# A change to a kernel

A Trainium2 kernel in raw Bass. Each change is traced through the code before it is run; then its result is given, and at the end why.

## The inputs

From the reference program:

~~~python
D_MODEL = 1024
BATCH = 1
SEQ = 1024
DEPTH = 1
DEC_BATCH = 8
DEC_SEQ = 1
PAST_LEN = 8192
PAGE_SIZE = 128
D_MIX = 2 * D_MODEL
D_LRU = D_MIX // 2
D_SSD = D_MIX - D_LRU
LRU_HEADS = 16
LRU_BS = D_LRU // LRU_HEADS
LRU_C = 8.0
SSD_HEAD_DIM = 64
SSD_HEADS = D_SSD // SSD_HEAD_DIM
SSD_GROUPS = 2
SSD_STATE = 128
SSD_CHUNK = 128
D_XBC = D_SSD + 2 * SSD_GROUPS * SSD_STATE
CONV_W = 4
D_FF = 256 * ((8 * D_MODEL // 3 + 255) // 256)
D_IN = 2 * D_LRU + D_SSD + D_XBC + SSD_HEADS
EPS = 1e-6
kernel_name = "hymba_rglru_ssd_macaron_step"
~~~

The reference program's inputs, by name, type and shape:

~~~text
x_prompt: float32 [1, 1024, 1024]
x_sample: float32 [8, 1, 1024]
state_lru_conv: float32 [1, 8, 3, 1024]
state_lru_h: float32 [1, 8, 1024]
state_ssd_conv: float32 [1, 8, 3, 1536]
state_ssd_h: float32 [1, 8, 16, 64, 128]
ffn1_norm: float32 [1, 1024]
ffn1_w_gate: float32 [1, 1024, 2816]
ffn1_w_up: float32 [1, 1024, 2816]
ffn1_w_down: float32 [1, 2816, 1024]
mix_norm: float32 [1, 1024]
w_in: float32 [1, 1024, 4624]
lru_conv_w: float32 [1, 4, 1024]
lru_conv_b: float32 [1, 1024]
lru_gate_a_w: float32 [1, 16, 64, 64]
lru_gate_a_b: float32 [1, 1024]
lru_gate_x_w: float32 [1, 16, 64, 64]
lru_gate_x_b: float32 [1, 1024]
lru_lambda: float32 [1, 1024]
lru_out_norm: float32 [1, 1024]
ssd_conv_w: float32 [1, 4, 1536]
ssd_conv_b: float32 [1, 1536]
ssd_dt_bias: float32 [1, 16]
ssd_a_log: float32 [1, 16]
ssd_d: float32 [1, 16]
ssd_norm: float32 [1, 1024]
w_out: float32 [1, 2048, 1024]
ffn2_norm: float32 [1, 1024]
ffn2_w_gate: float32 [1, 1024, 2816]
ffn2_w_up: float32 [1, 1024, 2816]
ffn2_w_down: float32 [1, 2816, 1024]
final_norm: float32 [1024]
~~~

## The kernel

This version passes the check below. Parts that the changes do not touch are left out, as marked.

~~~python
from contextlib import ExitStack
import concourse.bass as bass
from concourse import mybir
F32 = mybir.dt.float32
F32R = mybir.dt.float32r
ALU = mybir.AluOpType
ACT = mybir.ActivationFunctionType
AX_X = mybir.AxisListType.X
P = 128
PROMPT, DEC = 1024, 8
T = PROMPT + DEC
CHUNKS = 3
CH = T // CHUNKS
DM, DFF = 1024, 2816
KT = DM // P
FT = DFF // P
HEADS, HD, GROUPS, NST = 16, 64, 2, 128
GH = HEADS // GROUPS
QC = 128
NCH = PROMPT // QC
XT = 12
TAPS = 4
HIST = TAPS - 1
# ... lines 24 to 26 left out
LAST = len(FFN_BLOCKS) - 1
WHOLE = 2
BEHIND = 3
HT, QT = T // 2, T // 4
NG = FT - 2
# ... lines 32 to 38 left out
    return 6 * q + ORDER.index(name)
def stage_of(j):
    return (j % 6, j // 6) if j < 8 else (j % 2, 2 + (j - 8) // 2)
V_FFN1, V_MIX, V_FFN2, V_FINAL, V_LRU, V_SSD, V_D = (KT * n for n in range(7))
V_COLS = 7 * KT
PAR_TAP, PAR_BIAS, PAR_GA, PAR_GX, PAR_LAM, PAR_NEG = 0, 4, 5, 6, 7, 8
PARS = 9
CT = XT + KT
TOK = NCH + 1
# ... lines 48 to 54 stand in the diff
    def __init__(self, sem, base):
        self.sem, self.base = sem, base
    def past(self, n):
        return self.sem, self.base + n
class Plan:
    def __init__(self):
        self.units, self.at = {}, {}
        self.taken = [0, 0]
    def unit(self, name, src, nk):
        self.units[name] = (len(self.units), src, nk)
    def take(self, name, s):
        self.at[name] = (s, self.taken[s])
# ... lines 67 to 69 left out
def cut(x):
    return x.rearrange("p (c t) -> p c t", c=CHUNKS)
def halves(x):
    return x.rearrange("p (c t) -> p c t", c=2)
def make_plan(d):
    p = Plan()
    for tag, gate_up, down in (("1", d.gate_up1, d.down1), ("2", d.gate_up2, d.down2)):
# ... lines 77 to 92 left out
        for b, (first, n) in enumerate(FFN_BLOCKS):
            for m in range(KT):
                p.unit(("d" + tag, b, m), down[m, :, first * P:(first + n) * P], n)
    def ffn(tag, s):
        for b, (first, n) in enumerate(FFN_BLOCKS):
            for m in range(WHOLE if tag == "2" and b == LAST else KT):
# ... lines 99 to 134 left out
def build(nc, ins, outs):
# ... lines 136 to 146 left out
    with ExitStack() as ctx:
# ... lines 148 to 157 left out
        def at(name, tile, shape, dt=F32, skip=0):
            return nc.alloc_sbuf_tensor_at(name, [P, *shape], dt, offset=base + tile * TB + 4 * skip)
        rstd = sb("rstd", [P, T])
        vecs, ones, eps = sb("vecs", [P, V_COLS]), sb("ones", [P, P]), sb("eps", [P, 1])
        ident, tri, later = sb("ident", [P, P]), sb("tri", [P, P]), sb("later", [P, P])
# ... lines 163 to 167 left out
        dt_tok, a_tok = sb("dt_tok", [P, TOK, HEADS]), sb("a_tok", [P, TOK, HEADS])
        cdec = sb("cdec", [P, NCH, HEADS])
# ... lines 170 to 172 left out
        turned = sb("turned", [P, TOK])
        small = sb("small", [P, 3, DEC])
        dtw, pick = sb("dtw", [P, KT, 2 * HEADS], F32R), sb("pick", [P, HEADS])
        banks = ctx.enter_context(nc.psum_tensor("banks", [P, 8, 512], F32))
        set0, set1, pair = banks[:, 0:3, :], banks[:, 3:6, :], banks[:, 6:8, :]
        sets = (set0, set1)
        twos = [banks[:, n:n + 2, 0:QT] for n in (0, 2, 4, 6)]
        def whole(name):
            return sets[AT[name][0]][:, 0:CHUNKS, 0:CH]
# ... lines 182 to 184 left out
        def ffn_tiles(f, tag, x, tt, bb, gate, up, raw, op, sums, stage, late):
# ... lines 186 to 207 left out
        f1.tot = at("total1", Y + 15, [T])
        f1.c = [at(f"square1_{n}", Y + k, [T]) for n, k in enumerate((16, 12, 13))]
        m1 = Names()
        m1.tot = at("total_mix", XB + 2, [T])
        m1.c = [at(f"square_mix{n}", XB + k, [T]) for n, k in enumerate((3, 6))]
# ... lines 213 to 220 left out
        dt_rows = at("dt_rows", Y, [TOK * QC])
        soft = [at(f"soft{n}", Y + 4, [TOK * HEADS], skip=160 * n) for n in range(4)]
        bc_rows = at("bc_rows", Y + 5, [4 * P])
        state = [at(f"state{n}", Y + 14 + n, [DEC, P]) for n in range(4)]
        upd = [at(f"state_add{n}", Y + k, [DEC, P]) for n, k in enumerate((11, 7))]
        z_early = [at(f"early_z{n}", Y + 5 - n, [T]) for n in range(EARLY)]
        z_back = [at(f"z_back{n}", XB + 3 - n, [T]) for n in range(EARLY)]
        b_dec = [at(f"b_dec{g}", Y + k, [DEC, P]) for g, k in enumerate((8, 9))]
        c_dec = [at(f"c_dec{g}", Y + k, [DEC, P]) for g, k in enumerate((6, 10))]
        segr = at("seg_terms", Y, [HEADS, QC])
        segr_hi = at("seg_high", Y, [HEADS, QC], F32R)
        segr_lo = [at(f"seg_low{g}", Y + 2 + g, [GH, QC], F32R) for g in range(GROUPS)]
        lmat = [at(f"lmat{g}", Y + 2 + g, [GH, QC]) for g in range(GROUPS)]
        e2 = at("e2", Y + 4, [KT, QC])
# ... lines 235 to 238 left out
        cb = at("cb", Y + 8, [GROUPS, QC], skip=256)
        gates = at("gates", Y + 8, [P], skip=512)
        gates2 = at("gates2", Y + 8, [P], skip=768)
        gate_a, gate_x, decay = (at(n, Y + 9 + k, [T]) for k, n in enumerate(("gate_a", "gate_x", "decay")))
        lraw = gelu = [at("lru_even", Y + 12, [T]), at("lru_odd", Y + 14, [T])]
        lacc = at("lru_conv", Y + 13, [T])
        sq, sqn, tl = (at(n, Y + 15 + k, [T]) for k, n in enumerate(("power", "square", "total_lru")))
        zt, t0, t1 = (at(n, XB + k, [T]) for k, n in enumerate(("silu_z", "total_s0", "total_s1")))
# ... lines 247 to 251 left out
        f2 = Names()
        ffn_tiles(f2, "2", XB + 4, R0, Y, ((XB + 1, XB + 2), (XB + 6, XB + 11)), (XB + 3, Y + 16), (XB + 9, XB + 10), (XB + 4, XB + 5), XB + 7,
                  (Y + 17, XB), [(R0, R0 + 2), (R0 + 4, R0 + 6)])
        f2.tot = at("total3", XB, [T])
        f2.c = f2.u
        n_last = FFN_BLOCKS[LAST][1]
        down_at = [(R0 + 8, R0 + 10), (R0 + 12, R0 + 14)] + [(Y + 4 * k + 2, Y + 4 * k + 3) for k in range(4)]
        dw_hi = {m: at(f"down_hi{m}", a, [n_last * P], F32R) for m, (a, b) in enumerate(down_at, WHOLE)}
        dw_lo = {m: at(f"down_lo{m}", b, [n_last * P], F32R) for m, (a, b) in enumerate(down_at, WHOLE)}
# ... lines 261 to 263 left out
        f2.n_at, f2.n_end = pair, banks[:, 2, :]
        f2.g_at, f2.u_at = (whole_set[:, :, 0:CH] for whole_set in (sets[s], sets[1 - s]))
# ... lines 266 to 272 left out
        NORMS = ("ffn1", "mix", "lru", "ssd0", "ssd1", "ffn2", "final")
        squared, added, summed = ({n: sem(f"{n}_{w}") for n in NORMS} for w in ("squared", "added", "summed"))
# ... lines 275 to 279 left out
        f1.mix_ready, f2.mix_ready = counted("mixes_made", 4)
        f1.mix_hi, f2.mix_hi = counted("mixes_high", 4)
        f1.mix_lo, f2.mix_lo = counted("mixes_split", 4)
        f1.rooted, f2.rooted = counted("root_taken", 3)
        f1.taken, f2.taken = counted("plain_taken", 4)
        f1.t_first, f2.t_first = counted("mix_first", 4)
        f1.sums_ready, f2.sums_ready = counted("weight_sums", NG)
        f1.op_high, f2.op_high = counted("operand_high", 7 * NG)
        f1.op_ready, f2.op_ready = counted("operand_split", 7 * NG)
        f1.done, f2.done = counted("products", 7 * NG)
        f1.copied, f2.copied = counted("parts_copied", NG)
        f1.ev, f2.ev = counted("products_read", 6 * NG)
        f1.scaled, f2.scaled = counted("scaled", NG + 1)
        f1.silu, f2.silu = counted("silu_taken", pairs)
        f1.h_ready, f2.h_ready = counted("hidden_ready", pairs)
        f1.h_stored, f2.h_stored = counted("hidden_stored", 32 * pairs)
        f1.hid_hi, f2.hid_hi = counted("hidden_high", FT)
        f1.hidden, f2.hidden = counted("hidden_split", FT)
        f1.raw_landed, f2.raw_landed = zip(*(counted(f"raw_landed{n}", 16 * (NG // 2 + 1)) for n in range(4)))
        f1.stage_landed, f2.stage_landed = zip(*(counted(f"stage_landed{n}", 16 * (FT - 4) // 2) for n in range(2)))
# ... lines 300 to 311 left out
        gained = sem("final_gain")
        t_hi_done, t_split = sem("ssd_total_high"), sem("ssd_total_split")
        y_done_final, y_stored = sem("y_rows_ready"), sem("y_stored")
        piece_done, piece_read, root_taken = sem("piece_products_done"), sem("piece_read"), sem("piece_root_taken")
# ... lines 316 to 331 left out
        skip_ready = sem("skip_ready")
        gate_small = sem("gate_small")
        gates_landed, gate_products, gate_read = sem("gates_landed"), sem("gate_products"), sem("gate_read")
        decays, power, root_sem, gelu_done, mixed_ready, mixed_stored = (
            sem(n) for n in ("decays_ready", "power_ready", "root_ready", "gelu_ready", "mixed_ready", "mixed_stored"))
        mixed_landed, scanned = sem("mixed_landed"), sem("scanned")
        z_silu, gated, z_landed = (sem(n) for n in ("z_silu", "gated", "z_landed"))
        z_stored = [sem(f"z_stored{n}") for n in range(EARLY)]
        NH, NOPS = FT, 7 * NG
# ... lines 341 to 346 stand in the diff
                if u >= 2:
                    sp.wait_ge(split, u - 1)
                sp.dma_start(w_raw[u % 2][:, 0:nk * P], src).then_inc(landed[u % 2], 16)
            def x_tile(k):
                sp.dma_start(f1.x[:, k, :], d.xt[:, k, :]).then_inc(x_landed[k], 16)
            sp.dma_start(vecs[:], d.vecs).then_inc(vecs_landed, 16)
            first = plan.units["g1", 0][1]
            second = plan.units["u1", 0][1]
            sp.dma_start(w_raw[0][:, 0:SIDE], first[:, 0:SIDE]).then_inc(half_landed[0], 16)
# ... lines 356 to 359 left out
            sp.dma_start(w_raw[0][:, SIDE:], first[:, SIDE:]).then_inc(landed[0], 16)
# ... lines 361 to 382 left out
            def load_hidden(f, j):
                if j >= 6:
                    sp.wait_ge(*f.hidden.past(j - 5 if j < 8 else j - 1))
                n, _ = stage_of(j)
# ... lines 387 to 467 left out
            for q in range(XT):
# ... lines 469 to 471 left out
                if q == 4:
                    sp.wait_ge(x_stored, 16 * KT)
                    sp.wait_ge(summed["mix"], 1)
# ... lines 475 to 508 left out
            sp.wait_ge(state_read, 2 * NCH)
# ... lines 510 to 546 left out
            for c, here in enumerate(PIECES):
                for k in range(0, KT, 2):
                    sp.wait_ge(y_done_final, (c * KT + k) // 2 + 1)
                    sp.dma_start(d.y_out[:, k:k + 2, here], f2.x[:, k:k + 2, here]).then_inc(y_stored, 16)
            sp.wait_ge(y_stored, 16 * CHUNKS * KT // 2)
# ... lines 552 to 555 left out
        def gpsimd(pool):
# ... lines 557 to 562 left out
            def split_unit(name):
                u, _, nk = plan.units[name]
# ... lines 565 to 587 left out
            pool.affine_select(out=later[:], in_=later[:], compare_op=ALU.is_gt, fill=0.0, base=0,
                               pattern=[[-1, QC]], channel_multiplier=1).then_inc(consts, 1)
# ... lines 590 to 594 left out
            def ffn(f, skip=0):
# ... lines 596 to 602 left out
                for b, (first, n) in enumerate(FFN_BLOCKS):
                    for m in range(WHOLE if tag == "2" and b == LAST else KT):
                        if b == 0 and m < 2:
                            last = 2 * (m + 1) + 1
                            pool.wait_ge(*f.done.past(max(o for o in range(NOPS) if o % RING in (last - 1, last)) + 1))
                        split_unit(("d" + tag, b, m))
            def split_resident(m):
                u, _, nk = plan.units["d2", LAST, m]
                n = nk * P
                pool.wait_ge(used, U(("d2", 0 if m < WHOLE + 2 else 1, KT - 1)) + 1)
# ... lines 613 to 618 left out
            def first_seg_terms():
                pool.wait_ge(dt_ready, 1)
                pool.tensor_tensor(segr[:], tri[:].unsqueeze(1).broadcast_to([P, HEADS, QC]),
                                   a_tok[:, 0, :].unsqueeze(2).broadcast_to([P, HEADS, QC]), ALU.mult).then_inc(segr_ready, 1)
            for q in range(XT):
                split_unit(("xbc", q))
                if q == 1:
                    pool.memset(dt_rows[:, T:TOK * QC], 0.0).then_inc(cleared, 1)
# ... lines 627 to 631 left out
            def total(name, k, tot):
# ... lines 633 to 635 left out
                pool.tensor_tensor(tot[:], tot[:], sqn[:], ALU.add).then_inc(added[name], 1)
            for c in range(NCH):
# ... lines 638 to 645 left out
                if c < NCH - 1:
                    for g in range(GROUPS):
                        mine = a_lo[:, c + 1, g * GH:(g + 1) * GH].bitcast(F32)
                        pool.tensor_tensor(segr_lo[g][:], tri[:].unsqueeze(1).broadcast_to([P, GH, QC]),
                                           mine.unsqueeze(2).broadcast_to([P, GH, QC]), ALU.mult).then_inc(segr_low, 1)
# ... lines 651 to 669 left out
        def source(f, q, name):
            first, second = f.raw[2 * q % 4], f.raw[2 * q % 4 + 1]
# ... lines 672 to 675 left out
        def tensor(pe):
# ... lines 677 to 688 left out
            def products(name, hi, lo, hooks=None, ready=None, base=0):
                u, _, nk = plan.units[name]
# ... lines 691 to 699 left out
            def sums(name, tot, adds):
# ... lines 701 to 704 left out
                end.then_inc(summed[name], 1)
            def sums_ssd(g):
# ... lines 707 to 712 left out
                end.then_inc(summed[f"ssd{g}"], 1)
# ... lines 714 to 728 left out
            def norm_sum(f, name, adds):
                pe.wait_ge(*f.taken.past(3))
                pe.wait_ge(added[name], adds)
                for c in range(TOK):
                    rows = QC if c < NCH else DEC
                    end = pe.matmul(f.n_at[0:rows, 0, c * HEADS:(c + 1) * HEADS], f.tot[:, c * QC:c * QC + rows],
                                    ones[:, 0:HEADS], start=True, stop=True)
                end.then_inc(summed[name], 1)
            def norm_spread(f, name):
                pe.wait_ge(*f.rooted.past(2))
                for c in range(TOK):
                    rows = QC if c < NCH else DEC
# ... lines 741 to 744 left out
                end.then_inc(summed[name], 1)
# ... lines 746 to 784 left out
            def ffn(f):
                for q in range(NG):
                    group(f, q)
                for b, (first, n) in enumerate(FFN_BLOCKS):
                    for m in range(WHOLE if f.tag == "2" and b == LAST else KT):
                        if b == 0 and m == 0:
                            pe.wait_ge(*f.ev.past(read_number(NG - 1, "p3")))
                        products(("d" + f.tag, b, m), f.hh[first:first + n], f.hl[first:first + n],
                                 ready=f.hidden.sem if m == 0 else None, base=f.hidden.base + first)
# ... lines 794 to 840 left out
            def dt_unit():
                out = bank_set("dt")
                pe.wait_ge(dtw_split, 1)
                for turn in range(2):
                    for c in range(CHUNKS):
                        for g in range(4):
                            k, rows = 4 * turn + g, slice(g * 2 * HEADS, (g + 1) * 2 * HEADS)
# ... lines 848 to 858 left out
            def dt_widen():
                pe.wait_ge(dt_ready, 1)
                for h in range(HEADS):
                    for n, row in enumerate((dt_tok, a_tok)):
                        to = h // 2 * 2 + n
                        pe.matmul(pair[h % 2 * HD:(h % 2 + 1) * HD, 1, to * DEC:(to + 1) * DEC],
                                  row[0:DEC, NCH, h:h + 1].broadcast_to([DEC, HD]),
                                  ident[0:DEC, 0:DEC], start=True, stop=True)
                pe.matmul(pair[:, 1, 256:256 + P], ones[:], a_tok[:, 0:NCH, :].rearrange("p c h -> p (c h)"),
                          start=True, stop=True).then_inc(dt_wide, 1)
            def bc_turn():
                pe.wait_ge(dt_abs, 1)
                pe.wait_ge(xbc_ready, 4)
                for m in range(4):
                    end = pe.transpose(pair[0:DEC, 0, m * P:(m + 1) * P], xbc[:, m, PROMPT:T], ident[:])
                end.then_inc(bc_turned, 1)
            for q in range(XT):
                hooks = {0: {6: lambda: sums("mix", m1.tot, KT - 1)}, 3: {3: dt_turn}, 4: {6: bc_turn}, 5: {5: dt_widen}}.get(q)
# ... lines 877 to 882 left out
            def slot(c):
                here = slice(c * QC, (c + 1) * QC)
                def turn():
# ... lines 886 to 890 left out
                    for t in range(KT):
                        end = pe.transpose(set1[:, t // 4, t % 4 * P:(t % 4 + 1) * P], xbc[:, 4 + t, here], ident[:])
                    end.then_inc(x_turned, 1)
                    for g in range(GROUPS):
                        pe.transpose(set1[:, 2, g * P:(g + 1) * P], xbc[:, g, here], ident[:])
                    for g in range(GROUPS):
                        end = pe.matmul(set1[:, 2, (2 + g) * P:(3 + g) * P], xbc[:, g, here], xbc[:, 2 + g, here],
                                        start=True, stop=True)
                    end.then_inc(b_turned, 1)
                def seg(g):
# ... lines 901 to 908 left out
                    for n in range(2):
                        to, h = (set1 if g else pair)[:, n, :], g * GH + 4 * n
# ... lines 911 to 914 left out
                        for low, part in enumerate((segr_hi[:, h:h + 4, :], segr_lo[g][:, 4 * n:4 * n + 4, :])):
                            end = pe.matmul(to, later_r[:], part.rearrange("p h t -> p (h t)"),
                                            start=(low == 0), stop=(low == 1))
                    end.then_inc(seg_done, 1)
                def widen():
                    pe.wait_ge(lmat_exp, 2 * c + 1)
                    for h in range(HEADS):
                        t = h // 2
                        end = pe.matmul(pair[h % 2 * HD:(h % 2 + 1) * HD, t // 4, t % 4 * QC:(t % 4 + 1) * QC],
                                        a_tok[:, c, h:h + 1].broadcast_to([P, HD]), tri[:], start=True, stop=True)
                    end.then_inc(e2_done, 1)
                def outputs(g):
                    diag, off = (pair[:, 0, :], pair[:, 1, :]) if g else (set1[:, 2, :], set1[:, 0, :])
# ... lines 928 to 938 left out
                    for h in range(GH):
                        pe.matmul(diag[h % 2 * HD:(h % 2 + 1) * HD, h // 2 * QC:(h // 2 + 1) * QC],
                                  xdt[:, g * GH + h, :], lmat[g][:, h, :], start=True, stop=True)
                    for t in range(GH // 2 if c else 0):
                        pe.matmul(off[:, t * QC:(t + 1) * QC],
                                  ht[:, g * GH + 2 * t:g * GH + 2 * t + 2, :].rearrange("p h c -> p (h c)"),
                                  xbc[:, 2 + g, here], start=True, stop=True)
                    pe.matmul(carry, btok[:, g, :], xdd[g][:].rearrange("p h c -> p (h c)"),
                              start=True, stop=True).then_inc(y_products, 1)
                def gate():
# ... lines 949 to 953 left out
                    h0, h1 = slice(0, HD), slice(HD, P)
                    pe.matmul(set1[:, 2, 0:DEC], w[h0, :], lacc[h0, PROMPT:T], start=True, stop=True).then_inc(gate_small, 1)
                    for k in range(2):
                        tokens = slice(k * 512, (k + 1) * 512)
                        pe.matmul(pair[:, k, :], w[h1, :], lacc[h1, tokens], start=True, stop=True)
# ... lines 959 to 969 left out
            for c in range(NCH):
                slot(c)
            for t in range(EARLY, KT):
                if t == EARLY + 1:
                    pe.wait_ge(gate_read, 2 * NCH)
                hooks = {4: lambda: sums("lru", tl, KT - 1)} if t == 4 else None
# ... lines 976 to 986 left out
                        end = nine(out, u, 4 * g + k, tiles_of(s_hi), tiles_of(s_lo), 4 * g + k, k == 0, k == 3)
                    end.then_inc(half_done if g == 0 else used, 1)
            s = AT["os", KT - 1, 0][0]
            pe.wait_ge(set_free[s], plan.before_ffn2[s])
            plain(f2, ("g2", 0), f2.g_at, ready=x3_split)
            pe.wait_ge(set_free[1 - s], plan.before_ffn2[1 - s])
            plain(f2, ("u2", 0), f2.u_at)
            second_plain(f2)
# ... lines 995 to 1008 stand in the diff
                        pe.wait_ge(split, U(("d2", LAST, m)) + 1)
                        if m in (WHOLE, 5):
                            n = AT["d2", LAST, WHOLE - 1][0] ^ (m < 5)
                            pe.wait_ge(set_free[n], plan.taken[n])
                    else:
                        pe.wait_ge(piece_read, (c - 1) * (KT - WHOLE) + m - WHOLE + 1)
                    for k in range(n_last):
                        for n, (w, x) in enumerate(((dw_hi, f2.hh), (dw_hi, f2.hl), (dw_lo, f2.hh))):
                            end = pe.matmul(piece_bank(m, here), w[m][:, k * P:(k + 1) * P], x[FFN_BLOCKS[LAST][0] + k][:, here],
                                            start=(k == 0 and n == 0), stop=(k == n_last - 1 and n == 2))
# ... lines 1019 to 1025 stand in the diff
                    act.wait_ge(added[name], k - 2)
                act.activation(f.c[k % 2][:] if k else f.tot[:], src, ACT.Square).then_inc(squared[name], 1)
            def freed(name):
                s, n = AT[name]
                act.wait_ge(set_free[s], n + 1)
            def root(name, to, scale):
                s, n = AT["sum", name]
                act.wait_ge(summed[name], 1)
                act.activation(cut(to[:]), whole(("sum", name)), ACT.Sqrt, bias=eps[:, 0:1], scale=scale).then_inc(set_free[s], 1)
# ... lines 1035 to 1038 left out
            def first_operand(f, k, gain):
                scale = vecs[:, gain + k:gain + k + 1]
                return act.activation(f.bh[k][:], f.x[:, k, :].rearrange("p (a t) -> p a t", a=2), ACT.Copy, scale=scale)
            def mix_first(f, k, gain):
                act.activation(f.tf[k][:, 2, :], f.x[:, k, HT:T], ACT.Copy,
                               scale=vecs[:, gain + k:gain + k + 1]).then_inc(f.t_first.sem, 1)
# ... lines 1045 to 1050 left out
            def norm_root(f, name):
                act.wait_ge(summed[name], 1)
                sums = f.n_at[:, 0, 0:TOK * HEADS].rearrange("p (c h) -> p c h", h=HEADS)
                act.activation(turned[:, 0:NCH], sums[:, 0:NCH, 0], ACT.Sqrt, bias=eps[:, 0:1], scale=1.0 / DM)
                act.activation(turned[0:DEC, NCH:TOK], sums[0:DEC, NCH:TOK, 0], ACT.Sqrt, bias=eps[0:DEC, 0:1],
                               scale=1.0 / DM).then_inc(f.rooted.sem, 1)
            def norm_spread(f, name):
                act.wait_ge(summed[name], 2)
                act.activation(halves(rstd[:, 0:PROMPT]), f.n_at, ACT.Copy)
                act.activation(rstd[:, PROMPT:T], f.n_end[:, 0:DEC], ACT.Copy).then_inc(f.rooted.sem, 1)
# ... lines 1061 to 1088 left out
            def first_silu(f):
                act.wait_ge(*f.scaled.past(1))
                for tile in f.g[0]:
                    last = act.activation(tile[:], tile[:], ACT.Silu)
                last.then_inc(f.silu.sem, 1)
            def halved(x):
                return x.rearrange("p (c t) -> p c t", c=2)
            def part(f, q):
# ... lines 1097 to 1116 left out
            def group(f, q, extra=None):
                part(f, q)
# ... lines 1119 to 1141 left out
            def first_weights(s, landing, part):
                act.wait_ge(landing, 16)
                act.activation(w_hi[s][:, part], w_raw[s][:, part], ACT.Copy).then_inc(first_high_parts, 1)
            def first_square(k):
                if k >= 4:
                    act.wait_ge(added["ffn1"], k - 3)
                act.activation(f1.c[k % 3][:] if k else f1.tot[:], f1.x[:, SQUARES[k], :], ACT.Square).then_inc(squared["ffn1"], 1)
            first_weights(0, half_landed[0], slice(0, SIDE))
            first_high(0)
            first_weights(1, half_landed[1], slice(0, SIDE))
            for k in range(1, 3):
                first_high(k)
            first_weights(0, landed[0], slice(SIDE, KT * P))
            first_high(3)
            first_weights(1, landed[1], slice(SIDE, KT * P))
# ... lines 1157 to 1182 left out
            def prepare():
# ... lines 1184 to 1186 left out
                act.activation(lam[:, 1, :], lam[:, 1, :], ACT.Exp, scale=-1.0).then_inc(lam_exp, 1)
            groups_and_down(f1, {1: prepare})
            for m in range(KT):
                freed(("d1", LAST, m))
                act.activation(u_hi[:, m, :], f1.x[:, m, :], ACT.Copy, scale=vecs[:, V_MIX + m:V_MIX + m + 1]).then_inc(u_hi_done, 1)
                square("mix", m, f1.x[:, m, :], m1)
            root("mix", rstd, 1.0 / DM)
            def first_tap(q, raw, acc):
                act.activation(acc[:], raw[:], ACT.Identity,
                               scale=pars[:, q, HIST:HIST + 1], bias=pars[:, q, PAR_BIAS:PAR_BIAS + 1]).then_inc(tap0, 1)
                act.activation(tail[:, q, :], raw[:, PROMPT - HIST:T], ACT.Copy).then_inc(tails, 1)
            def dec_copies():
# ... lines 1199 to 1202 left out
                act.activation(cdec[:], pair[:, 1, 256:256 + P].rearrange("p (c h) -> p c h", c=NCH), ACT.Exp).then_inc(dec_ready, 1)
            def bc_copy():
                act.wait_ge(bc_turned, 1)
                act.activation(bc_rows[0:DEC, :], pair[0:DEC, 0, :], ACT.Copy).then_inc(bc_copied, 1)
            def decode_terms(t):
# ... lines 1208 to 1218 left out
                for b in range(DEC):
                    last = act.activation(upd[t % 2][:, b, :], b_dec[g][:, b, :], ACT.Copy, scale=dve_small[:, b:b + 1])
                last.then_inc(dec_terms, 1)
            for q in range(XT):
# ... lines 1223 to 1228 left out
                if q == 3:
                    act.wait_ge(dt_abs, 1)
                    act.activation(soft[0][:], soft[0][:], ACT.Exp, scale=-1.0).then_inc(dt_exp, 1)
# ... lines 1232 to 1238 left out
            def lru_gates(t):
# ... lines 1240 to 1249 left out
                for to, rows, at_rows, cols, bias in ((gate_a, h0, h0, 0, PAR_GA), (gate_x, h0, h1, 0, PAR_GX),
                                                      (gate_a, h1, h1, DEC, PAR_GA), (gate_x, h1, h0, DEC, PAR_GX)):
                    last = sigmoid(to[rows, PROMPT:T], set1[at_rows, 2, cols:cols + DEC], at_rows, bias)
                last.then_inc(gate_read, 1)
                for to, at_rows, bias in ((gate_a, h1, PAR_GA), (gate_x, h0, PAR_GX)):
                    last = sigmoid(halves(to[h1, 0:PROMPT]), pair[at_rows, 0:2, :], at_rows, bias)
                last.then_inc(gate_read, 1)
# ... lines 1257 to 1267 left out
            def lru_root(t):
                act.wait_ge(power, t + 1)
                act.activation(sq[:], sq[:], ACT.Sqrt).then_inc(root_sem, 1)
# ... lines 1271 to 1273 left out
            def seg_terms(c):
                act.wait_ge(seg_done, 2 * c)
                act.wait_ge(a_split, 1)
                for h in range(HEADS):
                    last = act.activation(segr_hi[:, h, :], tri[:], ACT.Copy, scale=a_hi[:, c, h:h + 1].bitcast(F32))
                last.then_inc(segr_ready, 1)
# ... lines 1280 to 1289 left out
            for c in range(NCH):
# ... lines 1291 to 1302 left out
                for g in range(GROUPS):
                    act.wait_ge(seg_done, 2 * c + g + 1)
                    act.activation(lmat[g][:].rearrange("p (a h) t -> p a (h t)", a=2), (set1 if g else pair)[:, 0:2, :],
# ... lines 1306 to 1314 left out
                if c:
# ... lines 1316 to 1319 left out
                    act.activation(e2[:].rearrange("p (a t) i -> p a (t i)", a=2), pair[:], ACT.Exp).then_inc(e2_exp, 1)
                    lru_gelu(c - 1)
                if c < NCH - 1:
# ... lines 1323 to 1327 left out
            lru_gates(NCH - 1)
            lru_square(NCH - 2)
            lru_decays(NCH - 1)
            lru_root(NCH - 1)
            lru_gelu(NCH - 1)
# ... lines 1333 to 1345 left out
            def lru_high(k):
                act.wait_ge(mixed_landed, 16 * KT)
                act.wait_ge(outputs_stored, 32)
                act.activation(l_hi[:, k, :], l_f32[:, k, :], ACT.Copy, scale=vecs[:, V_LRU + k:V_LRU + k + 1]).then_inc(l_hi_done, 1)
            for t in range(EARLY, KT):
                if t == 4:
                    root("lru", tl, 1.0 / DM)
# ... lines 1353 to 1359 left out
            for k in range(KT):
                if k >= 6:
                    z_square(k)
                act.activation(s_hi[:, k, :], xbc[:, 4 + k, :], ACT.Copy, scale=vecs[:, V_SSD + k:V_SSD + k + 1]).then_inc(s_hi_done, 1)
            for g, t in enumerate((t0, t1)):
                act.wait_ge(added[f"ssd{g}"], 3)
                act.activation(t_hi[:], t[:], ACT.Copy).then_inc(t_hi_done, 1)
                root(f"ssd{g}", t, 2.0 / DM)
# ... lines 1368 to 1381 left out
            def piece_square(c, m):
                here = PIECES[c]
                if m < WHOLE:
                    if c == 0:
                        freed(("d2", LAST, m))
                else:
                    act.wait_ge(piece_read, c * (KT - WHOLE) + m - WHOLE + 1)
                if m >= 3:
                    act.wait_ge(added["final"], (KT - 1) * c + m - 2)
                elif c and m:
                    act.wait_ge(added["final"], (KT - 1) * c)
                to = f2.c[m % 2] if m else f2.tot
                act.activation(to[:, here], f2.x[:, m, here], ACT.Square).then_inc(squared["final"], 1)
# ... lines 1395 to 1409 stand in the diff
                dve.wait_ge(squared[name], k + 1)
                if k:
                    dve.drain()
                    dve.tensor_tensor(f.tot[:], f.tot[:], f.c[k % 2][:], ALU.add).then_inc(added[name], 1)
            def reciprocal(name, to):
                s, n = AT["sum", name]
                dve.wait_ge(set_free[s], n + 1)
                dve.reciprocal(to[:], to[:])
                dve.drain()
# ... lines 1419 to 1426 left out
            def norm_turned(f):
                dve.wait_ge(*f.rooted.past(1))
                dve.reciprocal(turned[:, 0:NCH], turned[:, 0:NCH])
                dve.reciprocal(turned[0:DEC, NCH:TOK], turned[0:DEC, NCH:TOK]).then_inc(f.rooted.sem, 1)
# ... lines 1431 to 1454 left out
            def weight_sums(f, q):
                first, second = f.raw[2 * q % 4], f.raw[2 * q % 4 + 1]
                a11, a12, a21, a22 = first[:, 0:512], first[:, 512:1024], second[:, 0:512], second[:, 512:1024]
# ... lines 1458 to 1468 left out
            def scale(tile):
                return dve.tensor_tensor(tile[:], tile[:], rstd[:], ALU.mult)
            def product(f, i, n):
# ... lines 1472 to 1474 left out
                last = dve.tensor_tensor(f.u[n][:], f.g[i % 2][n][:], f.u[n][:], ALU.mult)
                if n:
                    last.then_inc(f.h_ready.sem, 1)
            def corners(f, q, between):
                last = q == NG - 1
                dst = f.u if q % 2 else f.g[(q // 2 + 1) % 2]
                c11, c12, c21 = dst[0][:, 0:HT], dst[0][:, HT:T], dst[1][:, 0:HT]
                c22, part = dst[1][:, HT:T], f.p[:]
# ... lines 1483 to 1495 left out
                join("p2", part, c11)
                join("p6", part, c21)
                join("p5", c21, part)
                join("p7", part, c22, (c21, c21))
                join("p3", part, c12)
                dve.drain()
                if not last:
                    dve.tensor_tensor(dst[0][:], dst[0][:], rstd[:], ALU.mult)
                return lambda: join("p4", c21, c21)
            def last_corner(f, q, finish):
                dst = f.u if q % 2 else f.g[(q // 2 + 1) % 2]
                finish()
                if q == NG - 1:
                    for j in range(5, 8):
                        hidden_low(f, j)
                    scale(dst[0])
                dve.drain()
                scale(dst[1]).then_inc(f.scaled.sem, 1)
            def hidden_low(f, j):
                n, _ = stage_of(j)
                dve.wait_ge(*f.hid_hi.past(j + 1))
                dve.tensor_tensor(f.hl[j][:], f.stage[n][:], f.hh[j][:].bitcast(F32), ALU.subtract).then_inc(f.hidden.sem, 1)
            def groups(f, extra):
                def opening():
                    dve.wait_ge(*f.taken.past(4))
                    norm_ready(f)
                    scale(f.g[0][0])
                first = {"p2": opening, "p6": lambda: scale(f.g[0][1]).then_inc(f.scaled.sem, 1),
                         "p5": lambda: (scale(f.u[0]), scale(f.u[1])), "p7": lambda: product(f, 0, 0),
                         "p3": lambda: (product(f, 0, 1), weight_sums(f, 1))}
                lows = {name: lambda j=j: hidden_low(f, j) for j, name in enumerate(("p2", "p6", "p5", "p7", "p3"))}
# ... lines 1527 to 1531 left out
                for q in range(NG):
# ... lines 1533 to 1536 left out
                    elif q == 0:
                        between = first
# ... lines 1539 to 1597 left out
            def prepare_steps():
# ... lines 1599 to 1605 left out
                for g in (2, 3):
                    dve.drain()
                    last = dve.tensor_tensor(pick[:], pick[:], ident[:, g * 2 * HEADS:(2 * g + 1) * HEADS], ALU.add)
                last.then_inc(dtw_split, 1)
# ... lines 1610 to 1623 left out
            for k in range(1, KT):
                dve.wait_ge(squared["ffn1"], k + 1)
                dve.drain()
                dve.tensor_tensor(f1.tot[:], f1.tot[:], f1.c[k % 3][:], ALU.add).then_inc(added["ffn1"], 1)
# ... lines 1628 to 1681 left out
            def dt_finish():
# ... lines 1683 to 1689 left out
                parts = [s[:] for s in soft[0:3]]
# ... lines 1691 to 1699 left out
                dve.tensor_tensor(a_lo, a_tok[:, 0:NCH, :], a_hi.bitcast(F32), ALU.subtract).then_inc(a_split, 1)
            def chunk_input(c):
# ... lines 1702 to 1705 left out
                dve.tensor_tensor(xdt[:], set1[:, 0:2, :].rearrange("p b (h c) -> p (b h) c", c=HD),
                                  dt_tok[:, c, :].unsqueeze(2).broadcast_to([P, HEADS, HD]), ALU.mult).then_inc(xdt_ready, 1)
# ... lines 1708 to 1733 left out
            def skip_and_state(c, g):
                here = slice(c * QC, (c + 1) * QC)
                rows = slice(4 * g, 4 * g + 4)
# ... lines 1737 to 1748 left out
                part = e2[:, rows, :]
                dve.tensor_tensor(part, part, off.rearrange("p (t i) -> p t i", t=4), ALU.mult).then_inc(off_read, 1)
# ... lines 1751 to 1758 left out
                dve.tensor_tensor(y, y, part, ALU.add).then_inc(y_done, 1)
# ... lines 1760 to 1791 left out
            for c in range(NCH):
# ... lines 1793 to 1798 left out
                dve.tensor_tensor(cb[:], set1[:, 2, 2 * P:4 * P].rearrange("p (g i) -> p g i", g=2),
                                  tri[:].unsqueeze(1).broadcast_to([P, GROUPS, QC]), ALU.mult)
# ... lines 1801 to 1811 left out
                scaled(("lx", c), lraw[c % 2][:], rstd)
# ... lines 1813 to 1824 left out
                scaled(("ly", c), gelu[c % 2][:], rstd)
# ... lines 1826 to 1831 left out
            lru_input(NCH - 1)
            lru_power(NCH - 1)
            dve.drain()
            scaled(("z", EARLY), zt[:], rstd)
            lru_scan_input(NCH - 1)
            lru_scan(NCH - 1)
            lru_mix(NCH - 1)
            def z_gate(t):
                dve.drain()
                if t > EARLY:
                    scaled(("z", t), zt[:], rstd)
# ... lines 1843 to 1847 left out
            for t in range(EARLY, KT):
# ... lines 1849 to 1851 left out
                if t == 5:
                    reciprocal("lru", tl)
                    dve.wait_ge(seg_done, 2 * NCH)
                    dve.tensor_copy(later_r[:], ones[:])
# ... lines 1856 to 1858 left out
            for m in range(KT):
                dve.drain()
                scaled(("ol", m), rstd[:], tl)
# ... lines 1862 to 1869 left out
                dve.tensor_tensor(f2.x[:, m, :], f2.x[:, m, :], rstd[:], ALU.add)
                if m == 4:
                    reciprocal("ssd0", t0)
                if m == 6:
                    reciprocal("ssd1", t1)
            for m in range(KT):
                for g, (r, done) in enumerate(((t0, half_done), (t1, used))):
# ... lines 1877 to 1879 left out
                    dve.tensor_tensor(cut(rstd[:]), sets[s][:, 0:CHUNKS, 0:CH], cut(r[:]), ALU.mult).then_inc(set_free[s], 1)
                    dve.drain()
                    last = dve.tensor_tensor(f2.x[:, m, :], f2.x[:, m, :], rstd[:], ALU.add)
                last.then_inc(x3_wide, 1)
# ... lines 1884 to 1893 left out
            def piece_residual(c, m):
                here = PIECES[c]
                if m >= WHOLE:
                    n = c * (KT - WHOLE) + m - WHOLE
                    dve.wait_ge(piece_done, n + 1)
                    tile = f2.x[:, m, here]
                    dve.scalar_tensor_tensor(tile, piece_bank(m, here), 0.5, tile, ALU.mult, ALU.add).then_inc(piece_read, 1)
            def piece_add(c, m):
                here = PIECES[c]
                dve.wait_ge(squared["final"], c * KT + m + 1)
                if m:
                    dve.drain()
                    dve.tensor_tensor(f2.tot[:, here], f2.tot[:, here], f2.c[m % 2][:, here],
# ... lines 1907 to 1927 stand in the diff
            block.sync(sync)
            block.gpsimd(gpsimd)
            block.scalar(scalar)
            block.tensor(tensor)
            block.vector(vector)
def kernel(x_prompt, x_sample, state_lru_conv, state_lru_h, state_ssd_conv, state_ssd_h,
           ffn1_norm, ffn1_w_gate, ffn1_w_up, ffn1_w_down, mix_norm, w_in,
           lru_conv_w, lru_conv_b, lru_gate_a_w, lru_gate_a_b, lru_gate_x_w, lru_gate_x_b,
           lru_lambda, lru_out_norm, ssd_conv_w, ssd_conv_b, ssd_dt_bias, ssd_a_log, ssd_d,
# ... lines 1937 to 1951 left out
    def gate_up(gate, up):
        return np.stack([tiles(gate), tiles(up)], 1).reshape(2 * FT, P, DM)
# ... lines 1954 to 1971 left out
    d_rows = np.broadcast_to(np.asarray(ssd_d)[0][:, None], (HEADS, HD)).reshape(DM)
# ... lines 1973 to 1975 left out
    ins = {
# ... lines 1977 to 1984 left out
        "heads": np.broadcast_to(np.stack([np.asarray(ssd_dt_bias)[0], np.asarray(ssd_a_log)[0]]), (P, 2, HEADS)),
# ... lines 1986 to 1992 left out
    outs = {"y": [P, KT, T], "tail": [P, CT, HIST + DEC], "kept": [P, CT, (HIST - 1) * DEC],
            "lru_h": [P, KT, 1 + DEC],
            "prompt_state": [P, DM], "state_out": [KT, P, DEC, NST]}
# ... lines 1996 to 2002 left out
    def rows(v):
        v = np.moveaxis(np.moveaxis(v, 0, -1), 0, -2)
        return v.reshape(v.shape[:-2] + (-1,))
    y = rows(y)
# ... lines 2007 to 2010 left out
    def conv_states(tail, kept):
        prompt = rows(tail[:, :, 0:HIST])
        kept = rows(kept).swapaxes(0, 1)
        return prompt[None, None], np.concatenate([kept, rows(tail[:, :, HIST:])[:, None]], 1)[None]
    p_lru_conv, s_lru_conv = conv_states(lru_tail, lru_kept)
    p_ssd_conv, s_ssd_conv = conv_states(ssd_tail, ssd_kept)
    h_rows = rows(lru_h)
# ... lines 2018 to 2023 left out
~~~

## The check

Each version is built for the chip and then run in the instruction-level simulator with its race detector on. The run must end, and the outputs must be finite and agree with the reference within bounds. A version can fail by a data race, a semaphore race, a deadlock, NaN or inf, wrong values, a read of memory that it has not written, or a refusal by the build. The simulator fills memory that was never written with NaN and refuses most reads of bytes that still belong to an earlier tile. The race detector takes semaphore waits and drains, with what follows from them, as order. Queue order serves between TensorE's matmuls and transposes, except in the row-tile case below; on another engine it does not order a compute instruction's write after an earlier compute instruction's read, whatever the distance. It also counts as data races, when nothing orders them, two engines on one PSUM bank and 32-partition quadrant, reads included; two matmuls from different row tiles of one tiling mode into one bank and quadrant; and two Pool instructions in which different Q7 cores both read or both write the same 16 partitions, the cores being counted from each operand's start partition. A wait on an engine's compute instruction covers its earlier compute instructions. Most reads of SBUF or PSUM bytes last written under another tensor's name are refused, padding included.

## Change 1, to the kernel above

~~~diff
--- before.py
+++ after.py
@@ -48,7 +48,7 @@
 EARLY = 2
 HIGHS = {2: (), 3: (), 4: (), 5: (0, 1, 2), 6: (3, 4, 5, 6, 7), 7: ()}
 SIDE = 512
-PIECES = [slice(0, 376), slice(376, 752), slice(752, T)]
+PIECES = [slice(0, 512), slice(512, 896), slice(896, T)]
 class Names:
     pass
 class Count:
@@ -341,6 +341,12 @@
         def piece_bank(m, here):
             s = AT["d2", LAST, WHOLE - 1][0] ^ (m < 5)
             return sets[s][:, (m - WHOLE) % 3, 0:here.stop - here.start]
+        def piece_chunks(c):
+            return [(t // QC, t, min(QC, T - t)) for t in range(PIECES[c].start, PIECES[c].stop, QC)]
+        def piece_sums(c):
+            first, full = PIECES[c].start // QC, PIECES[c].stop // QC
+            return first, full, pair[:, 1, 384 + 8 * first:384 + 8 * full].rearrange("p (j n) -> p j n", n=8)[:, :, 0]
+        last_rows = pair[0:DEC, 1, 384 + 8 * NCH:384 + 8 * NCH + 1]
         def sync(sp):
             def load(name):
                 u, src, nk = plan.units[name]
@@ -995,14 +1001,24 @@
             ffn(f2)
             def last_sum(c):
                 here, end = PIECES[c], c == CHUNKS - 1
-                out = pair[:, c % 2, 0:here.stop - here.start]
                 pe.wait_ge(added["final"], (KT - 1) * (c + 1) - end)
                 if end:
-                    pe.wait_ge(root_taken, 1)
-                    pe.matmul(out, ones[:], f2.tot[:, here], start=True, stop=False)
                     pe.wait_ge(squared["final"], CHUNKS * KT)
-                pe.matmul(out, ones[:], (f2.c[(KT - 1) % 2] if end else f2.tot)[:, here], start=not end,
-                          stop=True).then_inc(summed["final"], 1)
+                parts = (f2.tot, f2.c[(KT - 1) % 2]) if end else (f2.tot,)
+                for j, t, rows in piece_chunks(c):
+                    for n, part in enumerate(parts):
+                        last = pe.matmul(pair[0:rows, 1, 384 + 8 * j:392 + 8 * j], part[:, t:t + rows], ones[:, 0:8],
+                                         start=(n == 0), stop=(n == len(parts) - 1))
+                last.then_inc(summed["final"], 1)
+            def last_spread(c):
+                pe.wait_ge(root_taken, 2 * (c + 1))
+                if c >= 2:
+                    pe.wait_ge(y_done_final, KT // 2 * (c - 1))
+                for j, t, rows in piece_chunks(c):
+                    at = t - PIECES[c].start
+                    last = pe.matmul(pair[:, c % 2, at:at + rows], turned[0:rows, j:j + 1].broadcast_to([rows, P]),
+                                     ident[0:rows, 0:rows], start=True, stop=True)
+                last.then_inc(summed["final"], 1)
             for c, here in enumerate(PIECES):
                 for m in range(WHOLE, KT):
                     if c == 0:
@@ -1019,7 +1035,10 @@
                     end.then_inc(piece_done, 1)
                     if c and m == WHOLE:
                         last_sum(c - 1)
+                    if c and m == WHOLE + 1:
+                        last_spread(c - 1)
             last_sum(CHUNKS - 1)
+            last_spread(CHUNKS - 1)
         def scalar(act):
             def square(name, k, src, f):
                 if k >= 3:
@@ -1395,15 +1414,17 @@
                 act.activation(f2.x[:, m, here], f2.x[:, m, here], ACT.Copy,
                                scale=vecs[:, V_FINAL + m:V_FINAL + m + 1]).then_inc(gained, 1)
             def piece_root(c):
-                act.wait_ge(summed["final"], c + 1)
-                here = PIECES[c]
-                act.activation(rstd[:, here], pair[:, c % 2, 0:here.stop - here.start], ACT.Sqrt, bias=eps[:, 0:1],
-                               scale=1.0 / DM).then_inc(root_taken, 1)
+                act.wait_ge(summed["final"], 2 * c + 1)
+                first, full, sums = piece_sums(c)
+                end = act.activation(turned[:, first:full], sums, ACT.Sqrt, bias=eps[:, 0:1], scale=1.0 / DM)
+                if c == CHUNKS - 1:
+                    end = act.activation(turned[0:DEC, NCH:TOK], last_rows, ACT.Sqrt, bias=eps[0:DEC, 0:1], scale=1.0 / DM)
+                end.then_inc(root_taken, 1)
             for c in range(CHUNKS):
                 for m in range(KT):
-                    piece_square(c, m)
                     if c and m == WHOLE:
                         piece_root(c - 1)
+                    piece_square(c, m)
             piece_root(CHUNKS - 1)
         def vector(dve):
             def add(name, k, f):
@@ -1907,21 +1928,30 @@
                                       ALU.add).then_inc(added["final"], 1)
             def piece_scale(c, k):
                 here = PIECES[c]
+                n = here.stop - here.start
                 if k == 0:
-                    dve.wait_ge(root_taken, c + 1)
-                    dve.reciprocal(rstd[:, here], rstd[:, here])
-                    dve.drain()
+                    dve.wait_ge(summed["final"], 2 * c + 2)
                 dve.wait_ge(gained, c * KT + k + 2)
                 two = f2.x[:, k:k + 2, here]
-                dve.tensor_tensor(two, two, rstd[:, here].unsqueeze(1).broadcast_to([P, 2, here.stop - here.start]),
+                dve.tensor_tensor(two, two, pair[:, c % 2, 0:n].unsqueeze(1).broadcast_to([P, 2, n]),
                                   ALU.mult).then_inc(y_done_final, 1)
+            def piece_root(c):
+                first, full, _ = piece_sums(c)
+                dve.wait_ge(root_taken, 2 * c + 1)
+                end = dve.reciprocal(turned[:, first:full], turned[:, first:full])
+                if c == CHUNKS - 1:
+                    end = dve.reciprocal(turned[0:DEC, NCH:TOK], turned[0:DEC, NCH:TOK])
+                end.then_inc(root_taken, 1)
             for c in range(CHUNKS):
                 for m in range(KT):
                     piece_residual(c, m)
-                    if c and 3 <= m < 7:
-                        piece_scale(c - 1, 2 * (m - 3))
+                    if c and m == WHOLE:
+                        piece_root(c - 1)
+                    if c and m >= 4:
+                        piece_scale(c - 1, 2 * (m - 4))
                     if (c, m) != (CHUNKS - 1, KT - 1):
                         piece_add(c, m)
+            piece_root(CHUNKS - 1)
             for k in range(0, KT, 2):
                 piece_scale(CHUNKS - 1, k)
         with nc.Block() as block:
~~~

### Trace

1. The diff, hunk by hunk.
 - `PIECES` becomes 0:512, 512:896, 896:1032 (widths 512, 384, 136).
 - New helpers `piece_chunks`, `piece_sums` and `last_rows` address `pair[:, 1, 384 + 8*j ...]`, which is PSUM bank 7.
 - PE: `last_sum` writes token-major sums to bank 7. The new `last_spread` writes `pair[:, c % 2, ...]` from `turned` and `ident`. The `summed["final"]` count becomes two per piece.
 - PE loop: `last_spread(c - 1)` after the products of `m == WHOLE + 1`, with one more at the end.
 - ACT: `piece_root` writes `turned`, waits for `2 * c + 1`, and is called before `piece_square` at `m == WHOLE`.
 - DVE: the new `piece_root` takes reciprocals in `turned`. `piece_scale` reads PSUM directly and is called at m = 4..7 instead of 3..6.

2. Shapes. Piece 0 gives j = 0..3, piece 1 gives j = 4..6, piece 2 gives j = 7 with 128 rows and j = 8 with 8 rows. Sum columns are 384 + 8j, from 384 up to 456, inside 512. `piece_sums(2)` gives first = 7 and full = 1032 // 128 = 8. `last_rows` is [8, 1] at column 448, matching `turned[0:DEC, NCH:TOK]`. `piece_bank` is at most 512 fp32, one bank. Spread columns are 0:512 in bank 6 for c = 0, 0:384 in bank 7 for c = 1, and 0:136 in bank 6 for c = 2. The bank 7 spread stops exactly where the sums start, so no bytes overlap.

3. Values. `last_sum` has lhsT = `part[:, t:t+rows]` and rhs = `ones[:, 0:8]`, giving one token per row. The spread has lhsT = the broadcast reciprocal [rows, P] and rhs = identity, giving out[p, i] = turned[i]. In piece 2 the two parts go start then stop back to back for each j, so a later `start` clears no open group. The operands are legal: the matmuls read SBUF, and `piece_scale` has a single PSUM input (`pair`) beside `f2.x`. Every `turned` byte read by the spread was written by ACT and then by the DVE reciprocal: columns 0..7 in full and column 8 on 8 rows.

4. Does `root_taken` have two incrementers that can swap? ACT raises it to 2c+1, and DVE waits `2 * c + 1` and raises it to 2c+2. ACT's next increment waits for `summed["final"]` 2c+3, which is `last_sum(c+1)`, behind `last_spread(c)` on PE, and that waits `root_taken` 2(c+1). The increments are strictly ordered. `summed["final"]` is raised by PE alone in this stretch.

5. Deadlock? At c = 1, m = 2, PE finishes the products with `piece_read` 1, then `last_sum(0)` waits `added` 7, which is piece 0's seven adds. ACT at m = 2 first runs `piece_root(0)` on `summed` 1, giving `root_taken` 1. DVE runs `piece_residual(1, 2)` and then `piece_root(0)`, giving 2. PE's m = 3 products need `piece_read` 2, then `last_spread(0)` takes `root_taken` 2 and gives `summed` 2. DVE at m = 4 takes `summed` 2 for `piece_scale(0, 0)`. ACT's `piece_square(1, 2)` follows its root and needs `piece_read` 7, which DVE gave before waiting on the root. The same holds for c = 2 with `summed` 3 and 4. At the end `last_sum(2)`, both roots, `last_spread(2)` and the scales form a chain. No cycle appears.

6. Bank 6. `last_spread(0)` writes it, and `piece_scale(0, 0..6)` reads it during c = 1. The next writer is `last_spread(2)`, which waits `y_done_final` at KT // 2 * 1 = 4, the four scales of piece 0. That closes bank 6.

7. Bank 7, early users. `last_sum(0)` writes columns 384:416 and ACT's root reads them. `last_sum(1)` waits `added` 14, so `piece_add(1, 7)`, so `squared` 16 from ACT, which follows ACT's `piece_root(0)` at m = 2. That is ordered. `last_spread(1)` waits `root_taken` 4, after ACT's read of piece 1's sums. That is ordered too.

8. Bank 7, last trip. `piece_scale(1, k)` reads `pair[:, 1, 0:384]`, bank 7 on all partitions. In the c = 2 loop DVE runs `piece_scale(1, 0)` at m = 4, (1, 2) at m = 5, (1, 4) at m = 6, (1, 6) at m = 7. Question: is the last of these finished before `last_sum(2)` writes bank 7, columns 440:456?
 `last_sum(2)` has two waits. The first is `added["final"]` at 7*3 - 1 = 20. The adds count 7 + 7 + 6, because (2, 7) is skipped; the 20th is `piece_add(2, 6)`, issued at m = 6. It covers scales (1, 0), (1, 2), (1, 4), but `piece_scale(1, 6)` comes later in DVE's program.
 The second wait is `squared["final"]` at 24, the ACT square (2, 7). That waits `piece_read` 2*6 + 7 - 2 + 1 = 18, raised by `piece_residual(2, 7)`, and `added` 19. DVE's m = 7 trip is `piece_residual(2, 7)`, then `piece_scale(1, 6)`. So the increment PE depends on comes immediately before the scale and says nothing about it.

9. Can another PE wait supply the order? PE's c = 2, m = 7 products wait `piece_read` 12, an earlier residual. `last_spread(1)` waits `root_taken` 4, also earlier than the scale. The only `y_done_final` wait is in `last_spread(2)`, after `last_sum(2)`, and at 4 it covers only piece 0. ACT's gain copy follows the square and waits for no scale. No path orders `piece_scale(1, 6)` against `last_sum(2)`.
 The columns are disjoint, but the Trainium skill's PSUM page says a different address in the same bank and quadrant still collides, and that two engines must be guarded by bank × quadrant. The check counts that as a data race.

10. A second collision in the same spot: ACT's `piece_root(2)` waits `summed` 5, given by `last_sum(2)`, and reads bank 7 columns 440:449. Nothing orders it with the DVE read in `piece_scale(1, 6)` either, and read against read between two engines also counts.

11. Remaining places. `last_spread(2)` writes bank 6 only, and `piece_scale(2, k)` reads it on `summed` 6. The SP stores wait for y_done_final = (c*8 + k)//2 + 1, with counts unchanged at four per piece.

12. Weighing. Values, shapes, semaphore counts and progress all hold. The fault is the missing order between DVE's `piece_scale(1, 6)` reading bank 7 and PE's `last_sum(2)` writing it, with ACT's `piece_root(2)` read behind it. The absence of order does not depend on the schedule, so the race detector is forecast to report a data race, a PSUM bank conflict.

Verdict before the run: it fails with a data race (chance of passing: 5 in 100).

### Result

The version failed with a data race.

~~~text
PsumBankConflict: PSUM bank conflict (core 0): PE WRITE(banks) and the earlier DVE READ(banks) both use PSUM bank 7, partitions 0-31, and nothing orders them: the earlier instruction is DVE instruction #1263 and engine PE is only synchronized with DVE instructions through #1262.
Prior Instruction I-23406 : DVE TensorTensor wait:S[final_gain]>=16 out=[dt.float32@x2_215_set+6704:[[8256, 128], [1032, 2], [1, 384]]] in=[dt.float32@x2_215_set+6704:[[8256, 128], [1032, 2], [1, 384]], dt.float32@banks_set+3584:[[4096, 128], [0, 2], [1, 384]]] op=AluOpType.mult  update:S[y_rows_ready]++1
Current Instruction I-20295 :  PE Matmult wait:S[final_squared]>=24 out=[dt.float32@banks_set+4024:[[4096, 128], [1, 8]]] in=[dt.float32@ones_set:[[128, 128], [1, 8]], dt.float32@total3_308_set+896:[[1032, 128], [1, 128]]] start_tensor_calc=True stop_tensor_calc=False tile_size=(128, 128) tile_position=(0, 0) 
~~~

## Trying a fix

Steps 8 and 9 found this. The earlier DVE TensorTensor I-23406, #1263, is `piece_scale(1, 6)`; the current PE Matmult I-20295, waiting `final_squared` 24, is `last_sum(2)`. Its order stops at #1262. Eight on `y_done_final` covers that scale; step 10's read follows.

~~~diff
--- before.py
+++ after.py
@@ -1005,4 +1005,5 @@
                 if end:
                     pe.wait_ge(squared["final"], CHUNKS * KT)
+                    pe.wait_ge(y_done_final, KT // 2 * c)
                 parts = (f2.tot, f2.c[(KT - 1) % 2]) if end else (f2.tot,)
                 for j, t, rows in piece_chunks(c):
~~~

With c = 2 the wait is for 8, the increment of `piece_scale(1, 6)`. ACT's root waits for `summed` 5 and inherits the order. That scale needs only `summed` 4 and `gained` 16, both independent of `last_sum(2)`, so no cycle forms. Later scales follow in DVE order. Bank 6 is already guarded. The remaining risk is a second fault hidden behind this one, such as another use of `turned`. Chance of passing: 88 in 100.

The patched version passed the check.

The pass confirms that eight on `y_done_final` orders `piece_scale(1, 6)` before `last_sum(2)`, and that no fault in `turned` lay behind it; it was not run on a chip. The patch cures the fault and gives up only that overlap. In `last_spread(2)` the wait at 4 is now redundant. "needs only" is false: DVE first passes `piece_residual(2, 7)`, needing `piece_done` 18, which PE raises before `last_sum(2)`.

## Why change 1 failed

The deciding rule is the check's: two engines on one PSUM bank and 32-partition quadrant need an order between them, whichever columns they use. Before the change DVE scaled from `rstd` in SBUF. Only ACT's root read the `pair` sums, and `last_sum(2)` waited for `root_taken` 1, which covered the last read of its bank.

The PSUM page measures collisions at disjoint columns of one bank and quadrant, giving wrong data and error 1004, so a run on a chip could return wrong data and that error if the accesses overlap in time (not run).

The trace in hindsight. The forecast was right, and by the true cause. Steps 8 and 9 decided it, and their counts of 20 and 18 hold when recounted. Step 1 errs in a detail, as `piece_chunks` returns token ranges and itself addresses no PSUM. Step 10's second collision was not reported, as the run stopped first; in the patched version ACT's `piece_root(2)` waits for `summed` 5, which now comes after the DVE read. The patched version ran to its end with one wait more than the failing one, which bears out step 5's claim of no cycle.

To carry over. When a change lets a second engine read a PSUM bank in place, list every later access by another engine to that bank in the 32-partition quadrants it reads, disjoint columns included, and check that the order before it covers the last reader, not merely the instruction just ahead of that reader.
